# Dilated biased attention block followed by a gated convolution block, with residuals

A Trainium2 kernel in Tile, and a series of changes to it. Each change is traced through the code, then its result is given.

The kernel streams 480 weight blocks: in step n, stage loads block n + 3 through nc.sync, nc.scalar rounds it to the F32R tile hi, and nc.vector or nc.gpsimd forms the remainder lo. TensorE then multiplies each block as three products of high and low parts into the four PSUM banks of tag "acc". Blocks 0 to 319 feed the attention of eight sets of two heads, 320 to 351 its output projection and residual, 352 to 447 the gates and the 31-tap convolution, and 448 to 479 the last projection. Most other work hangs in the table steps, which each step runs after its matmuls, while run_line meters the convolution taps on nc.vector against a modelled clock of 2.64 per step. Dependencies follow the order in which the code writes accesses, and tiles of one tag hand slots on at first writes.

## The inputs

The reference program's inputs, by name, type and shape:

~~~text
x: float32 [1, 256, 2048]
norm_g: float32 [2, 2048]
rel_bias: float32 [32, 48]
a_w_in: float32 [1, 2048, 20480]
a_q_gain: float32 [1, 3, 128]
a_k_gain: float32 [1, 3, 128]
a_w_out: float32 [1, 2048, 2048]
b_w_in: float32 [1, 2048, 6144]
b_b_in: float32 [1, 6144]
b_conv_w: float32 [1, 31, 2048]
b_conv_b: float32 [1, 2048]
b_ln_g: float32 [1, 2048]
b_ln_b: float32 [1, 2048]
b_w_out: float32 [1, 2048, 2048]
b_b_out: float32 [1, 2048]
~~~

## The kernel

This version passes the check below.

~~~python
import math
from contextlib import ExitStack
import numpy as np
import concourse.bass as bass
import concourse.tile as tile
from concourse import mybir
from concourse.masks import make_identity
from concourse._compat import with_exitstack
F32 = mybir.dt.float32
F32R = mybir.dt.float32r
AF = mybir.ActivationFunctionType
ALU = mybir.AluOpType
AX = mybir.AxisListType
P = 128
D = 2048
S = 256
KT = D // P
NH = 16
NG = 3
DILATION = (1, 4, 16)
WINDOW = (128, 512, 2048)
NSET = 8
CG = 5
TAPS = 31
EPS = 1e-6
NEG = -1.0e30
N_BUCKETS = 32
MAX_DISTANCE = 2048
V_G0, V_G1, V_QG, V_KG, V_BIN = 0, 16, 32, 35, 38
V_CB, V_LG, V_LB, V_BO, V_CW = 86, 102, 118, 134, 150
V_N = V_CW + KT * TAPS
V_HEAD = V_BIN
@with_exitstack
def hybrid_kernel(ctx: ExitStack, tc: tile.TileContext, x_perm, x_nat, vecs, rel, onehot, maskrow,
                  w_in, w_out, v_in, v_out, out):
    nc = tc.nc
    cpool = ctx.enter_context(tc.tile_pool(name="cpool", bufs=1))
    wpool = ctx.enter_context(tc.tile_pool(name="wpool", bufs=5))
    bpool = ctx.enter_context(tc.tile_pool(name="bpool", bufs=1))
    dram = ctx.enter_context(tc.tile_pool(name="dram", bufs=1, space=bass.MemoryType.DRAM))
    psum = ctx.enter_context(tc.tile_pool(name="psum", bufs=1, space=bass.MemoryType.PSUM))
    ctx.enter_context(tc.manual_schedule())
    def bank(tag, name, bufs):
        return psum.tile([P, 512], F32, tag=tag, name=name, bufs=bufs)
    def acc_tile(name):
        return bank("acc", name, 4)
    def t_tile(name):
        return bank("t", name, 2)
    N_A = NSET * CG * 8
    N_WO = N_A + 2 * KT
    N_VI = N_WO + 6 * KT
    N_ALL = N_VI + 2 * KT
    LEAD = 3
    steps = {}
    def at(n, fn, *args):
        steps.setdefault(n, []).append((fn, args))
    units, z_next = [], 0
    for j in range(KT):
        units += [2 * j, 2 * j + 1]
        if j % 2 and j > 2:
            units.append(32 + z_next)
            z_next += 1
    units += [32 + j for j in range(z_next, KT)]
    def source(n):
        if n < N_A:
            return w_in[n]
        if n < N_WO:
            return w_out[n - N_A]
        if n < N_VI:
            return v_in[2 * units[(n - N_WO) // 2] + (n - N_WO) % 2]
        return v_out[n - N_VI]
    def low_engine(n):
        if n < N_WO + 6:
            return nc.vector
        if n < N_VI - 3:
            return nc.gpsimd
        return nc.vector if n % 3 == 0 else nc.gpsimd
    staged = {}
    def stage(n, parts=1):
        raw = wpool.tile([P, 1024], F32, tag="raw", name=f"raw{n}")
        hi = wpool.tile([P, 1024], F32R, tag="hi", name=f"hi{n}")
        lo = wpool.tile([P, 1024], F32R, tag="lo", name=f"lo{n}")
        for p in range(parts):
            sl = slice(p * 1024 // parts, (p + 1) * 1024 // parts)
            nc.sync.dma_start(raw[:, sl], source(n)[:, sl])
            nc.scalar.copy(hi[:, sl], raw[:, sl])
            low_engine(n).tensor_tensor(lo[:, sl], raw[:, sl], hi[:, sl].bitcast(F32), op=ALU.subtract)
        staged[n] = hi, lo
    vec = cpool.tile([P, V_N], F32, name="vec")
    ident = cpool.tile([P, P], F32, name="ident")
    ones = cpool.tile([P, 1], F32, name="ones")
    nhalf = cpool.tile([P, 4], F32, name="nhalf")
    nc.gpsimd.memset(ones, 1.0)
    nc.gpsimd.memset(nhalf, -0.5)
    def rsqrt_mean(dst, src, count, n):
        nc.gpsimd.tensor_scalar(dst, src, 1.0 / count, EPS, op0=ALU.mult, op1=ALU.add)
        nc.gpsimd.tensor_tensor(dst, dst, nhalf[:, :n], op=ALU.pow)
    xh = bpool.tile([P, KT, S], F32R, tag="xh", name="xh")
    xl = bpool.tile([P, KT, S], F32R, tag="xl", name="xl")
    yh = bpool.tile([P, NH, S], F32R, tag="yh", name="yh")
    yl = bpool.tile([P, NH, S], F32R, tag="yl", name="yl")
    ph1 = ExitStack()
    apool = ph1.enter_context(tc.tile_pool(name="apool", bufs=1))
    r0 = cpool.tile([P, 2], F32, name="r0")
    nr0 = cpool.tile([P, 2], F32, name="nr0")
    gqk = cpool.tile([P, NG], F32, name="gqk")
    ssx = apool.tile([P, S], F32, name="ssx")
    def load_x(c):
        xr = apool.tile([P, 2, S], F32, tag=("sc", "pr")[c % 2], name=f"xr{c}", bufs=2)
        nc.sync.dma_start(xr, x_perm[:, c * 2:(c + 1) * 2, :])
        if c == 0:
            nc.sync.dma_start(vec[:, :V_HEAD], vecs[:, :V_HEAD])
        for i in range(2):
            k = c * 2 + i
            g0 = vec[:, V_G0 + k:V_G0 + k + 1]
            nc.scalar.activation(xh[:, k, :], xr[:, i, :], AF.Copy, scale=g0)
            nc.vector.scalar_tensor_tensor(xl[:, k, :], xr[:, i, :], g0, xh[:, k, :].bitcast(F32),
                                           op0=ALU.mult, op1=ALU.subtract)
        sq = apool.tile([P, 2, S], F32, tag="sq", name=f"xsq{c}", bufs=2)
        nc.gpsimd.tensor_tensor(sq, xr, xr, op=ALU.mult)
        if c == 0:
            nc.gpsimd.tensor_tensor(ssx, sq[:, 0], sq[:, 1], op=ALU.add)
        else:
            nc.gpsimd.tensor_tensor(sq[:, 0], sq[:, 0], sq[:, 1], op=ALU.add)
            nc.gpsimd.tensor_tensor(ssx, ssx, sq[:, 0], op=ALU.add)
    def token_sums(ps, c0, src):
        for b in range(2):
            nc.tensor.matmul(ps[:, c0 + b:c0 + b + 1], lhsT=src[:, b * P:(b + 1) * P], rhs=ones, start=True, stop=True)
    def first_norm():
        ps = t_tile("ps_r0")
        token_sums(ps, 0, ssx)
        st = cpool.tile([P, 2], F32, name="st_r0")
        nc.vector.tensor_copy(st, ps[:, :2])
        rsqrt_mean(r0, st, D, 2)
        nc.gpsimd.tensor_scalar(nr0, r0, -1.0, 0.0, op0=ALU.mult, op1=ALU.add)
        nc.vector.scalar_tensor_tensor(gqk, vec[:, V_QG:V_QG + NG], P ** -0.5, vec[:, V_KG:V_KG + NG],
                                       op0=ALU.mult, op1=ALU.mult)
        nc.sync.dma_start(vec[:, V_HEAD:], vecs[:, V_HEAD:])
    btab = dram.tile([NH, 4096], F32, name="btab")
    brow = {}
    def bias_load(f):
        if f == 0:
            brow["rb"] = apool.tile([N_BUCKETS, NG * NH], F32, name="rb")
            nc.sync.dma_start(brow["rb"], rel)
            brow["oh"] = apool.tile([N_BUCKETS, 1024], F32, tag="bt", name="oh", bufs=2)
            brow["row"] = apool.tile([NH, 1024], F32, tag="bt", name="row", bufs=2)
        nc.sync.dma_start(brow["oh"], onehot[:, f * 1024:(f + 1) * 1024])
        nc.sync.dma_start(brow["row"], bass.AP(tensor=maskrow.tensor, offset=maskrow.offset + f * 1024,
                                               ap=[[0, NH], [1, 1024]]))
    def bias_rows(f, half):
        ps = t_tile(f"ps_b{f}_{half}")
        for g, c0, c1 in (((0, 0, 512),), ((1, 0, 256), (2, 256, 512)))[half]:
            nc.tensor.matmul(ps[:NH, c0:c1], lhsT=brow["rb"][:, g * NH:(g + 1) * NH],
                             rhs=brow["oh"][:, half * 512 + c0:half * 512 + c1], start=True, stop=True)
        row = brow["row"][:, half * 512:(half + 1) * 512]
        nc.vector.tensor_tensor(row, ps[:NH, :], row, op=ALU.add)
    def bias_store(f):
        nc.sync.dma_start(btab[:, f * 1024:(f + 1) * 1024], brow["row"])
    for f in range(4):
        at(8 + 6 * f, bias_load, f)
        at(10 + 6 * f, bias_rows, f, 0)
        at(11 + 6 * f, bias_rows, f, 1)
        at(12 + 6 * f, bias_store, f)
    biases = {}
    def load_bias(head):
        bt = apool.tile([P, 2, 512], F32, tag="bt", name=f"bt{head}", bufs=2)
        base = btab[:, :]
        for f in range(4):
            src = bass.AP(tensor=base.tensor, offset=base.offset + head * 4096 + f * 1024,
                          ap=[[1, 64], [128, 8], [1, 64]])
            p0 = (f % 2) * 64
            nc.sync.dma_start(bt[p0:p0 + 64, f // 2, :].rearrange("p (s i) -> p s i", s=8), src)
        biases[head] = bt
    acc_a = {}
    def project(n):
        hi, lo = staged.pop(n)
        cg, kc = divmod(n, 8)
        if kc == 0:
            acc_a[cg] = [acc_tile(f"acc{cg}_{b}") for b in range(2)]
        acc = acc_a[cg]
        for i in range(2):
            k = kc * 2 + i
            wh, wl = hi[:, i * 512:(i + 1) * 512], lo[:, i * 512:(i + 1) * 512]
            for b in range(2):
                sl = slice(b * P, (b + 1) * P)
                nc.tensor.matmul(acc[b], lhsT=xh[:, k, sl], rhs=wh, start=k == 0, stop=False)
                nc.tensor.matmul(acc[b], lhsT=xl[:, k, sl], rhs=wh, start=False, stop=False)
                nc.tensor.matmul(acc[b], lhsT=xh[:, k, sl], rhs=wl, start=False, stop=k == KT - 1)
    class Set:
        pass
    sets = [Set() for _ in range(NSET)]
    for hs in range(NSET):
        sets[hs].qk, sets[hs].qn, sets[hs].rq, sets[hs].pq, sets[hs].pp = {}, {}, {}, {}, {}
        sets[hs].hs = hs
    def qk_sums(hs, g):
        acc = acc_a[hs * CG + g]
        for b in range(2):
            n = f"{hs}_{g}_{b}"
            sq = apool.tile([P, 4, P], F32, tag="sq", name=f"sq{n}", bufs=2)
            nc.scalar.activation(sq, acc[b].rearrange("p (c d) -> p c d", c=4), AF.Square, scale=r0[:, b:b + 1])
            ss = apool.tile([P, 4], F32, tag="ss", name=f"ss{n}", bufs=2)
            nc.vector.tensor_reduce(ss, sq, op=ALU.add, axis=AX.X)
            rq = apool.tile([P, 4], F32, tag="rq", name=f"rq{n}", bufs=2)
            rsqrt_mean(rq, ss, P, 4)
            nc.gpsimd.tensor_scalar(rq, rq, r0[:, b:b + 1], 0.0, op0=ALU.mult, op1=ALU.add)
            sets[hs].rq[g, b] = rq
    def qk_norm(hs, g):
        acc = acc_a.pop(hs * CG + g)
        for b in range(2):
            qn = apool.tile([P, 4, P], F32, tag="qn", name=f"qn{hs}_{g}_{b}", bufs=2)
            nc.vector.tensor_tensor(qn, acc[b].rearrange("p (c d) -> p c d", c=4),
                                    sets[hs].rq[g, b][:, :, None].to_broadcast([P, 4, P]), op=ALU.mult)
            sets[hs].qn[g, b] = qn
    def qk_turn(hs, g, b):
        ps = t_tile(f"psq{hs}_{g}_{b}").rearrange("p (c d) -> p c d", c=4)
        qn = sets[hs].qn.pop((g, b))
        for c in range(4):
            nc.tensor.transpose(ps[:, c, :], qn[:, c, :], ident)
        sets[hs].pq[g, b] = ps
    def qk_split(hs, g, b):
        if b == 0:
            qh = apool.tile([P, 4, S], F32R, tag="qh", name=f"qh{hs}_{g}", bufs=3)
            ql = apool.tile([P, 4, S], F32R, tag="ql", name=f"ql{hs}_{g}", bufs=3)
            sets[hs].qk[g] = qh, ql
        qh, ql = sets[hs].qk[g]
        ps = sets[hs].pq.pop((g, b))
        sl = slice(b * P, (b + 1) * P)
        nc.scalar.copy(qh[:, 0:2, sl], ps[:, 0:2])
        nc.scalar.activation(qh[:, 2:4, sl], ps[:, 2:4], AF.Copy, scale=gqk[:, g:g + 1])
        nc.vector.tensor_tensor(ql[:, 0:2, sl], ps[:, 0:2], qh[:, 0:2, sl].bitcast(F32), op=ALU.subtract)
        nc.vector.scalar_tensor_tensor(ql[:, 2:4, sl], ps[:, 2:4], gqk[:, g:g + 1],
                                       qh[:, 2:4, sl].bitcast(F32), op0=ALU.mult, op1=ALU.subtract)
    def v_split(hs, part, width):
        acc = acc_a[hs * CG + 3 + part]
        out_ = []
        for b in range(2):
            vh = apool.tile([P, width], F32R, tag=f"vh{part}", name=f"vh{hs}_{part}_{b}", bufs=2)
            vl = apool.tile([P, width], F32R, tag=f"vl{part}", name=f"vl{hs}_{part}_{b}", bufs=2)
            nc.scalar.activation(vh, acc[b][:, :width], AF.Copy, scale=r0[:, b:b + 1])
            nc.vector.scalar_tensor_tensor(vl, acc[b][:, :width], r0[:, b:b + 1], vh.bitcast(F32),
                                           op0=ALU.mult, op1=ALU.subtract)
            out_.append((vh, vl))
        if part == 0:
            sets[hs].v01 = out_
        else:
            sets[hs].v2 = out_
    def z_take(hs):
        acc = acc_a.pop(hs * CG + 4)
        sets[hs].zs = []
        for b in range(2):
            zs = apool.tile([P, S], F32, tag="zs", name=f"zs{hs}_{b}", bufs=2)
            nc.scalar.activation(zs, acc[b][:, 256:512], AF.Copy, scale=r0[:, b:b + 1])
            sets[hs].zs.append(zs)
    def z_gate(hs):
        for b in range(2):
            zs = sets[hs].zs[b]
            e = apool.tile([P, S], F32, tag="e", name=f"e{hs}_{b}", bufs=2)
            nc.scalar.activation(e, zs, AF.Exp, scale=-1.0)
            nc.vector.tensor_scalar(e, e, 1.0, None, op0=ALU.add)
            nc.vector.reciprocal(e, e)
            nc.vector.tensor_tensor(zs, zs, e, op=ALU.mult)
    class Unit:
        pass
    def scores(u):
        u.sl = slice(u.b * P, (u.b + 1) * P)
        u.ps = bank("s", f"s{u.n}", 1)
        for g, (c0, c1, ks) in enumerate(((0, 256, slice(0, S)), (256, 384, u.sl), (384, 512, u.sl))):
            qh, ql = u.set.qk[g]
            h = u.h
            nc.tensor.matmul(u.ps[:, c0:c1], lhsT=qh[:, h, u.sl], rhs=qh[:, 2 + h, ks], start=True, stop=False)
            nc.tensor.matmul(u.ps[:, c0:c1], lhsT=qh[:, h, u.sl], rhs=ql[:, 2 + h, ks], start=False, stop=False)
            nc.tensor.matmul(u.ps[:, c0:c1], lhsT=ql[:, h, u.sl], rhs=qh[:, 2 + h, ks], start=False, stop=True)
    def softmax(u):
        sc = apool.tile([P, 512], F32, tag="sc", name=f"sc{u.n}", bufs=2)
        u.m = apool.tile([P, 4], F32, tag="m", name=f"m{u.n}", bufs=4)
        nc.vector.tensor_tensor(sc.rearrange("p (s i) -> p s i", s=8), u.ps.rearrange("p (s i) -> p s i", s=8),
                                biases[u.head][:, u.b, :].rearrange("p (s i) -> p s i", s=8)[:, :, ::-1], op=ALU.add)
        nc.vector.tensor_reduce(u.m[:, 1:2], sc, op=ALU.max, axis=AX.X, negate=True)
        u.pr = apool.tile([P, 4, P], F32, tag="pr", name=f"pr{u.n}", bufs=2)
        nc.scalar.activation(u.pr.rearrange("p a b -> p (a b)"), sc, AF.Exp, bias=u.m[:, 1:2], accum_out=u.m[:, 2:3])
    def weigh(u):
        nc.vector.reciprocal(u.m[:, 3:4], u.m[:, 2:3])
        pr = u.pr.rearrange("p a b -> p (a b)")
        nc.gpsimd.tensor_scalar(pr, pr, u.m[:, 3:4], 0.0, op0=ALU.mult, op1=ALU.add)
    def turn(u):
        u.pt = t_tile(f"pt{u.n}").rearrange("p (c q) -> p c q", c=4)
        for c in range(4):
            nc.tensor.transpose(u.pt[:, c, :], u.pr[:, c, :], ident)
    def split(u):
        if u.b == 0:
            u.set.pp[u.h] = apool.tile([P, 4, 4, P], F32R, tag="pp", name=f"pp{u.n}", bufs=1)
        pp = u.set.pp[u.h]
        hi, lo = pp[:, :, 1 + u.b, :], pp[:, :, 3 * u.b, :]
        nc.scalar.copy(hi, u.pt)
        nc.vector.tensor_tensor(lo, u.pt, hi.bitcast(F32), op=ALU.subtract)
    def values(st, h):
        pp, v01, v2 = st.pp.pop(h), st.v01, st.v2
        st.po = bank("o", f"o{st.hs}_{h}", 1)
        po = st.po
        cs = slice(h * P, (h + 1) * P)
        for i in range(2):
            vh, vl = v01[i]
            for n, (w, m) in enumerate(((vh, pp[:, i, 1:3, :]), (vh, pp[:, i, 0:4:3, :]), (vl, pp[:, i, 1:3, :]))):
                nc.tensor.matmul(po[:, P:3 * P], lhsT=w[:, cs], rhs=m, start=i == 0 and n == 0, stop=False,
                                 skip_group_check=True)
        for b in range(2):
            q0 = (1 + b) * P
            for i, ((vh, vl), col) in enumerate(((v01[b], 2 + h), (v2[b], h))):
                cs = slice(col * P, (col + 1) * P)
                nc.tensor.matmul(po[:, 2 * b * P:2 * (b + 1) * P], lhsT=vh[:, cs], rhs=pp[:, 2 + i, 2 * b:2 * b + 2, :],
                                 start=False, stop=False, skip_group_check=True)
                nc.tensor.matmul(po[:, q0:q0 + P], lhsT=vl[:, cs], rhs=pp[:, 2 + i, 1 + b, :],
                                 start=False, stop=i == 1, skip_group_check=True)
    def gated(st, h):
        po = st.po.rearrange("p (c q) -> p c q", c=4)
        xs = apool.tile([P, 2, P], F32, tag="xs", name=f"xs{st.hs}_{h}", bufs=1)
        st.y = apool.tile([P, 2, P], F32, tag="y", name=f"y{st.hs}_{h}", bufs=2)
        nc.scalar.copy(xs, po[:, 0:4:3, :])
        nc.vector.tensor_tensor(st.y, po[:, 1:3, :], xs, op=ALU.add)
        nc.vector.tensor_tensor(st.y, st.y, st.gz[:, h, :, :], op=ALU.mult)
    def y_split(st, h):
        head = 2 * st.hs + h
        src = st.y.rearrange("p b (f i) -> p (b f) i", f=2)
        hi = yh[:, head, :].rearrange("p (i f) -> p f i", f=4)
        lo = yl[:, head, :].rearrange("p (i f) -> p f i", f=4)
        nc.scalar.copy(hi, src)
        nc.vector.tensor_tensor(lo, src, hi.bitcast(F32), op=ALU.subtract)
    def z_turn(hs):
        sets[hs].pz = t_tile(f"pz{hs}").rearrange("p (h b q) -> p h b q", h=2, b=2)
        for h in range(2):
            for b in range(2):
                nc.tensor.transpose(sets[hs].pz[:, h, b, :], sets[hs].zs[b][:, h * P:(h + 1) * P], ident)
    def z_put(hs):
        sets[hs].gz = apool.tile([P, 2, 2, P], F32, tag="gz", name=f"gz{hs}", bufs=1)
        nc.scalar.copy(sets[hs].gz, sets[hs].pz)
    for hs in range(NSET):
        n0 = hs * CG * 8
        last = hs == NSET - 1
        for h in range(2):
            at(n0 + 34 + 2 * h, load_bias, 2 * hs + h)
        for g in range(NG):
            e = n0 + g * 8 + 7
            if e == 7:
                at(e + 1, first_norm)
                at(e + 2, qk_sums, hs, g)
            else:
                at(e + 1, qk_sums, hs, g)
            at(e + 3, qk_norm, hs, g)
            e += hs > 0 and g == 0
            at(e + 4, qk_turn, hs, g, 0)
            at(e + 5, qk_split, hs, g, 0)
            at(e + 5, qk_turn, hs, g, 1)
            at(e + 6, qk_split, hs, g, 1)
        at(n0 + 32, v_split, hs, 0, 512)
        e = n0 + 39
        at(e + 1 - last, v_split, hs, 1, 256)
        at(e + 1 - last, z_take, hs)
        at(e + 2, z_gate, hs)
        for i in range(4):
            u = Unit()
            u.set, u.h, u.b, u.head, u.n = sets[hs], i // 2, i % 2, 2 * hs + i // 2, f"{hs}_{i}"
            t = e + 1 + 2 * i if last else e + 3 + 3 * i
            for dt, fn in ((0, scores), (1, softmax), (2, weigh), (3, turn), (4, split)):
                at(t + dt, fn, u)
            if u.b == 1:
                at(t + 5, values, sets[hs], u.h)
                at(t + 6, gated, sets[hs], u.h)
                at(t + 7, y_split, sets[hs], u.h)
        at(e + 4 + 2 * last, z_turn, hs)
        at(e + 5 + 2 * last, z_put, hs)
    oacc = {}
    def project_out(n, n0, mh, ml, tag):
        hi, lo = staged.pop(n)
        m = n - n0
        if m < KT:
            if m == 0:
                oacc["w"] = [acc_tile(f"{tag}w{i}") for i in range(4)]
            for ct in range(8):
                acc = oacc["w"][ct // 2][:, (ct % 2) * S:(ct % 2 + 1) * S]
                wh, wl = hi[:, ct * P:(ct + 1) * P], lo[:, ct * P:(ct + 1) * P]
                nc.tensor.matmul(acc, lhsT=wh, rhs=mh[:, m, :], start=m == 0 and ct % 2 == 0, stop=False,
                                 skip_group_check=True)
                nc.tensor.matmul(acc, lhsT=wh, rhs=ml[:, m, :], start=False, stop=False, skip_group_check=True)
                nc.tensor.matmul(acc, lhsT=wl, rhs=mh[:, m, :], start=False, stop=m == KT - 1, skip_group_check=True)
                oacc[ct] = acc
        else:
            ct, half = 8 + (m - KT) // 2, m % 2
            if half == 0:
                oacc[ct] = acc_tile(f"{tag}{ct}")[:, :S]
            products(oacc[ct], hi, lo, half, mh, ml)
    def products(acc, hi, lo, half, mh, ml):
        for i in range(8):
            k = half * 8 + i
            wh, wl = hi[:, i * P:(i + 1) * P], lo[:, i * P:(i + 1) * P]
            nc.tensor.matmul(acc, lhsT=wh, rhs=mh[:, k, :], start=k == 0, stop=False)
            nc.tensor.matmul(acc, lhsT=wh, rhs=ml[:, k, :], start=False, stop=False)
            nc.tensor.matmul(acc, lhsT=wl, rhs=mh[:, k, :], start=False, stop=k == KT - 1)
    f = Set()
    def load_residual():
        f.x1 = bpool.tile([P, KT, S], F32, tag="xh", name="x1")
        for q in range(4):
            at(N_A + 1 + 2 * q, nc.sync.dma_start, f.x1[:, q * 4:(q + 1) * 4, :], x_nat[:, q * 4:(q + 1) * 4, :])
    def open_second():
        ph1.close()
        f.pool = ctx.enter_context(tc.tile_pool(name="fpool", bufs=1))
        f.hh = f.pool.tile([P, KT, S], F32R, name="hh")
        f.hl = f.pool.tile([P, KT, S], F32R, name="hl")
        f.gate = f.pool.tile([P, KT, S], F32, name="gate")
        f.d = bpool.tile([P, KT, S], F32, tag="xl", name="d")
        f.ss1 = f.pool.tile([P, S], F32, name="ss1")
        f.r1 = f.pool.tile([P, S], F32, name="r1")
        f.mu = f.pool.tile([P, S], F32, name="mu")
        f.usum = f.pool.tile([P, S], F32, name="usum")
        f.dsum = f.pool.tile([P, S], F32, name="dsum")
        f.qsum = f.pool.tile([P, S], F32, name="qsum")
    def residual(ct):
        nc.vector.tensor_tensor(f.x1[:, ct, :], oacc.pop(ct), f.x1[:, ct, :], op=ALU.add)
    def square_sum(ct):
        if ct == 0:
            nc.scalar.activation(f.ss1, f.x1[:, ct, :], AF.Square)
            return
        sq = f.pool.tile([P, S], F32, tag="sq1", name=f"sq1_{ct}", bufs=2)
        nc.scalar.activation(sq, f.x1[:, ct, :], AF.Square)
        (nc.vector if ct == KT - 1 else nc.gpsimd).tensor_tensor(f.ss1, f.ss1, sq, op=ALU.add)
    def h_split(ct):
        g1 = vec[:, V_G1 + ct:V_G1 + ct + 1]
        nc.scalar.activation(f.hh[:, ct, :], f.x1[:, ct, :], AF.Copy, scale=g1)
        nc.vector.scalar_tensor_tensor(f.hl[:, ct, :], f.x1[:, ct, :], g1, f.hh[:, ct, :].bitcast(F32),
                                       op0=ALU.mult, op1=ALU.subtract)
    at(N_A, load_residual)
    at(N_A + 14, open_second)
    for ct in range(KT):
        if ct < 8:
            at(N_A + KT - 1, residual, ct)
            at(N_A + KT + ct // 2, h_split, ct)
            at(N_A + KT + ct // 2, square_sum, ct)
        else:
            e = N_A + KT + 2 * (ct - 8) + 1
            at(e, residual, ct)
            at(e, h_split, ct)
            at(e, square_sum, ct)
    def spread(ps, c0, col):
        for b in range(2):
            nc.tensor.matmul(ps[:, c0 + b * P:c0 + (b + 1) * P], lhsT=col[:, b:b + 1].to_broadcast([P, P]), rhs=ident,
                             start=True, stop=True)
    def r1_sums():
        f.ps = acc_tile("ps_r1")
        token_sums(f.ps, 0, f.ss1)
        st = f.pool.tile([P, 2], F32, name="st_r1")
        nc.vector.tensor_copy(st, f.ps[:, :2])
        f.rc = f.pool.tile([P, 2], F32, name="rc_r1")
        rsqrt_mean(f.rc, st, D, 2)
    def r1_spread():
        spread(f.ps, S, f.rc)
        nc.scalar.copy(f.r1, f.ps[:, S:2 * S])
    at(N_WO, r1_sums)
    at(N_WO + 1, r1_spread)
    bacc_ = {}
    def project_b(n):
        hi, lo = staged.pop(n)
        i, half = divmod(n - N_WO, 2)
        if half == 0:
            bacc_[units[i]] = acc_tile(f"b{units[i]}")[:, :S]
        products(bacc_[units[i]], hi, lo, half, f.hh, f.hl)
    line = []
    HALF_J = 6
    clock = [0.0]
    def busy(us):
        clock[0] += us
    def run_line(now):
        clock[0] = max(clock[0], now)
        while line and clock[0] < now + 2.64:
            cost, fn, args = line.pop(0)[1:]
            fn(*args)
            busy(cost)
    def glu_gate(j):
        f.tg = f.pool.tile([P, S], F32, tag="tg", name=f"tg{j}", bufs=2)
        nc.vector.tensor_tensor(f.tg, bacc_.pop(2 * j + 1), f.r1, op=ALU.mult)
        bg = V_BIN + 16 + j
        nc.scalar.activation(f.tg, f.tg, AF.Sigmoid, bias=vec[:, bg:bg + 1])
        busy(0.34)
    def glu_value(j):
        f.ta = f.pool.tile([P, S], F32, tag="ta", name=f"ta{j}", bufs=2)
        nc.vector.tensor_tensor(f.ta, bacc_.pop(2 * j), f.r1, op=ALU.mult)
        busy(0.34)
    def glu(j):
        u = f.pool.tile([P, TAPS - 1 + S], F32, tag="u", name=f"u{j}", bufs=3)
        nc.gpsimd.memset(u[:, :TAPS - 1], 0.0)
        nc.vector.scalar_tensor_tensor(u[:, TAPS - 1:], f.ta, vec[:, V_BIN + j:V_BIN + j + 1], f.tg,
                                       op0=ALU.add, op1=ALU.mult)
        busy(0.4)
        if j == 0:
            conv_line(j, u)
        else:
            at(f.n + 1, conv_line, j, u)
    def conv_line(j, u):
        c = []
        cw = V_CW + j * TAPS
        before = [i for i, x in enumerate(line) if x[0] == ("merge", j - 2)]
        first = (("first", j), 0.0, conv_first, (j, u, cw, c))
        if before:
            line.insert(before[0] + 1, first)
        else:
            conv_first(j, u, cw, c)
        for t in range(2, TAPS):
            line.append((("tap", j), 0.4, conv_tap, (u, cw, c, t)))
        line.append((("merge", j), 0.7, conv_merge, (j, c)))
    def conv_first(j, u, cw, c):
        tags = (("s", "o"), ("t", "t"))[j % 2]
        c += [bank(tags[i], f"c{j}_{i}", 2 if tags[i] == "t" else 1)[:, :S] for i in range(2)]
        nc.scalar.activation(c[0], u[:, 0:S], AF.Identity, scale=vec[:, cw:cw + 1], bias=vec[:, V_CB + j:V_CB + j + 1])
        nc.scalar.activation(c[1], u[:, 1:1 + S], AF.Copy, scale=vec[:, cw + 1:cw + 2])
    def conv_tap(u, cw, c, t):
        nc.vector.scalar_tensor_tensor(c[t % 2], u[:, t:t + S], vec[:, cw + t:cw + t + 1], c[t % 2],
                                       op0=ALU.mult, op1=ALU.add)
    def conv_merge(j, c):
        half = f.pool.tile([P, S], F32, tag="half", name=f"half{j}", bufs=2)
        if j <= HALF_J:
            nc.scalar.copy(half, c[1])
        else:
            nc.vector.tensor_tensor(half, c[1], f.mu, op=ALU.subtract)
        nc.vector.tensor_tensor(f.d[:, j, :], c[0], half, op=ALU.add)
        if j == 0:
            nc.gpsimd.tensor_copy(f.usum, f.d[:, 0, :])
        elif j < HALF_J:
            nc.gpsimd.tensor_tensor(f.usum, f.usum, f.d[:, j, :], op=ALU.add)
            if j == HALF_J - 1:
                at(f.n + 2, mid_sums)
                at(f.n + 4, mid_spread)
        elif j == HALF_J:
            nc.vector.tensor_tensor(f.d[:, :j + 1, :], f.d[:, :j + 1, :], f.mu[:, None, :].to_broadcast([P, j + 1, S]),
                                    op=ALU.subtract)
            busy(2.2)
            at(f.n + 1, gather, 0)
            at(f.n + 2, gather, j)
            for i in range(1, j):
                at(f.n + 2 + 4 * i, gather, i)
        else:
            gather(j)
            if j == KT - 1:
                at(f.n + 1, ln_sums)
    def mid_sums():
        f.ps = acc_tile("ps_mid")
        token_sums(f.ps, 0, f.usum)
        f.mc = f.pool.tile([P, 2], F32, name="mc")
        nc.vector.tensor_scalar(f.mc, f.ps[:, :2], 1.0 / (HALF_J * P), None, op0=ALU.mult)
    def mid_spread():
        spread(f.ps, S, f.mc)
        nc.scalar.copy(f.mu, f.ps[:, S:2 * S])
    def gather(j):
        d = f.d[:, j, :]
        eng = nc.vector if j == KT - 1 else nc.gpsimd
        if j == 0:
            nc.scalar.activation(f.qsum, d, AF.Square)
            return
        sq = f.pool.tile([P, S], F32, tag="sq1", name=f"lsq{j}", bufs=2)
        nc.scalar.activation(sq, d, AF.Square)
        eng.tensor_tensor(f.qsum, f.qsum, sq, op=ALU.add)
        if j == HALF_J:
            nc.gpsimd.tensor_copy(f.dsum, d)
        elif j > HALF_J:
            eng.tensor_tensor(f.dsum, f.dsum, d, op=ALU.add)
    def ln_sums():
        f.ps = acc_tile("ps_ln")
        token_sums(f.ps, 0, f.dsum)
        token_sums(f.ps, 2, f.qsum)
        st = f.pool.tile([P, 4], F32, name="st_ln")
        nc.vector.tensor_scalar(st, f.ps[:, :4], 1.0 / D, None, op0=ALU.mult)
        vv = f.pool.tile([P, 2], F32, name="vv")
        nc.vector.tensor_tensor(vv, st[:, :2], st[:, :2], op=ALU.mult)
        nc.vector.tensor_tensor(vv, st[:, 2:4], vv, op=ALU.subtract)
        f.rn = f.pool.tile([P, 4], F32, name="rn")
        rsqrt_mean(f.rn[:, :2], vv, 1, 2)
        nc.vector.scalar_tensor_tensor(f.rn[:, 2:4], st[:, :2], -1.0, f.rn[:, :2], op0=ALU.mult, op1=ALU.mult)
        at(f.n + 2, ln_spread)
    def ln_spread():
        ps = t_tile("ps_rn")
        spread(ps, 0, f.rn[:, 0:2])
        spread(ps, S, f.rn[:, 2:4])
        f.rnb = f.pool.tile([P, 2, S], F32, name="rnb")
        nc.scalar.copy(f.rnb.rearrange("p a b -> p (a b)"), ps)
        f.bh = bpool.tile([P, KT, S], F32R, tag="yh", name="bh")
        f.bl = bpool.tile([P, KT, S], F32R, tag="yl", name="bl")
        for q in range(KT // 2):
            t = max(f.n + 1 + q, N_VI + 2 * q - 8)
            for dt, fn in enumerate((norm, norm_silu, norm_gate, norm_high, norm_low)):
                at(t + dt, fn, q)
    def norm(q):
        js = slice(2 * q, 2 * q + 2)
        uq = f.d[:, js, :]
        for i in range(2):
            nc.vector.tensor_tensor(uq, uq, f.rnb[:, i:i + 1, :].to_broadcast([P, 2, S]), op=(ALU.mult, ALU.add)[i])
    def norm_silu(q):
        for j in (2 * q, 2 * q + 1):
            nc.scalar.activation(f.d[:, j, :], f.d[:, j, :], AF.Silu, scale=vec[:, V_LG + j:V_LG + j + 1],
                                 bias=vec[:, V_LB + j:V_LB + j + 1])
    def norm_gate(q):
        js = slice(2 * q, 2 * q + 2)
        nc.vector.tensor_tensor(f.d[:, js, :], f.d[:, js, :], f.gate[:, js, :], op=ALU.mult)
    def norm_high(q):
        js = slice(2 * q, 2 * q + 2)
        nc.scalar.copy(f.bh[:, js, :], f.d[:, js, :])
    def norm_low(q):
        js = slice(2 * q, 2 * q + 2)
        nc.vector.tensor_tensor(f.bl[:, js, :], f.d[:, js, :], f.bh[:, js, :].bitcast(F32), op=ALU.subtract)
    def z_scale(j):
        nc.vector.tensor_tensor(f.gate[:, j, :], bacc_.pop(32 + j), f.r1, op=ALU.mult)
        busy(0.34)
    def z_silu(j):
        nc.scalar.activation(f.gate[:, j, :], f.gate[:, j, :], AF.Silu, bias=vec[:, V_BIN + 32 + j:V_BIN + 33 + j])
    def add_bias(j):
        nc.scalar.activation(f.x1[:, j, :], f.x1[:, j, :], AF.Identity, bias=vec[:, V_BO + j:V_BO + j + 1])
    glu_end = 0
    for i, un in enumerate(units):
        e = N_WO + 2 * i + 1
        if un >= 32:
            at(e + (i < len(units) - 1), z_scale, un - 32)
        elif un % 2 == 0:
            at(e + 1, glu_value, un // 2)
        else:
            late = 0 if un == 1 else 1
            at(e + late, glu_gate, un // 2)
            at(e + late + 1, glu, un // 2)
            glu_end = e + late + 1
    for i, un in enumerate(units):
        e = N_WO + 2 * i + 1
        if un >= 32:
            j = un - 32
            at(max(e + 2, glu_end + 2 + j // 2), z_silu, j)
    for j in range(KT):
        at(N_WO + 12 + 3 * j, add_bias, j)
    def store(ct):
        o = f.pool.tile([P, S], F32, tag="ob", name=f"ob{ct}", bufs=8)
        nc.vector.tensor_tensor(o, oacc.pop(ct), f.x1[:, ct, :], op=ALU.add)
        if ct == KT - 1:
            nc.sync.dma_start(out[ct], o)
        else:
            at(f.n + 1, nc.sync.dma_start, out[ct], o)
    for ct in range(KT):
        if ct < 8:
            at(N_VI + KT - 1, store, ct)
        else:
            at(N_VI + KT + 2 * (ct - 8) + 1, store, ct)
    load_x(0)
    stage(0, 2)
    make_identity(nc, ident)
    for n in range(1, LEAD):
        load_x(n)
        stage(n)
    for n in range(N_ALL):
        f.n = n
        if n + LEAD < N_ALL:
            if n + LEAD < 8:
                load_x(n + LEAD)
            stage(n + LEAD)
        if n < N_A:
            project(n)
        elif n < N_WO:
            project_out(n, N_A, yh, yl, "wo")
        elif n < N_VI:
            project_b(n)
        else:
            project_out(n, N_VI, f.bh, f.bl, "vo")
        for fn, args in steps.pop(n, ()):
            fn(*args)
        if N_WO <= n:
            run_line(2.64 * (n - N_WO))
def _bucket(dist):
    half = N_BUCKETS // 2
    d = np.maximum(dist, 1).astype(np.float32)
    ratio = np.log(d / np.float32(half)).astype(np.float32) / np.float32(math.log(MAX_DISTANCE / half))
    large = half + (ratio * np.float32(N_BUCKETS - half)).astype(np.int32)
    return np.where(dist < half, dist, np.minimum(large, N_BUCKETS - 1))
def _bias_constants():
    onehot = np.zeros((N_BUCKETS, 4, 8, 128), np.float32)
    mask = np.full((4, 8, 128), NEG, np.float32)
    for f in range(4):
        for s in range(8):
            g = 0 if s < 4 else 1 if s < 6 else 2
            fk = s if s < 4 else 2 * (f // 2) + s % 2
            dil, win = DILATION[g], WINDOW[g]
            for j in range(127):
                dist = 4 * (j - 63) + f - fk
                if dist >= 0 and dist % dil == 0 and dist <= win:
                    mask[f, s, j] = 0.0
                    onehot[int(_bucket(np.array(dist))), f, s, j] = 1.0
    return onehot.reshape(N_BUCKETS, 4096), mask.reshape(1, 4096)
def _tiles(w):
    c = w.shape[1] // P
    return w.reshape(2, 8, P, c, P).transpose(3, 0, 2, 1, 4).reshape(c, 2, P, 1024)
def _out_chunks(w):
    rows = w[:, :1024].reshape(KT, P, 1024)
    return np.concatenate([rows, _tiles(w[:, 1024:]).reshape(KT, P, 1024)])
def kernel(**inputs):
    import concourse.bacc as _bacc
    import concourse.tile as _tile
    from concourse.bass_utils import run_bass_kernel_spmd as _run
    a = {k: np.asarray(v) for k, v in inputs.items()}
    x = a["x"][0]
    arrays = {}
    arrays["x_perm"] = x.reshape(64, 4, KT, P).transpose(3, 2, 1, 0).reshape(P, KT, S)
    arrays["x_nat"] = x.reshape(S, KT, P).transpose(2, 1, 0)
    def cols(v):
        return v.reshape(-1, P).T
    arrays["vecs"] = np.concatenate([
        cols(a["norm_g"][0]), cols(a["norm_g"][1]), a["a_q_gain"][0].T, a["a_k_gain"][0].T,
        cols(a["b_b_in"][0]), cols(a["b_conv_b"][0]), cols(a["b_ln_g"][0]), cols(a["b_ln_b"][0]),
        cols(a["b_b_out"][0]),
        a["b_conv_w"][0].reshape(TAPS, KT, P).transpose(2, 1, 0).reshape(P, KT * TAPS)], axis=1)
    arrays["rel"] = a["rel_bias"]
    arrays["onehot"], arrays["maskrow"] = _bias_constants()
    w = a["a_w_in"][0].reshape(D, 10, NSET, 2 * P)
    order = [0, 1, 3, 4, 6, 7, 2, 5, 8, 9]
    w = np.stack([w[:, o] for o in order], axis=2)
    w = w.reshape(8, 2, P, NSET, CG, 512).transpose(3, 4, 0, 2, 1, 5)
    arrays["w_in"] = w.reshape(NSET * CG * 8, P, 1024)
    arrays["w_out"] = _out_chunks(a["a_w_out"][0])
    vi = a["b_w_in"][0].reshape(D, 3, KT, P)
    ag = vi[:, :2].transpose(0, 2, 1, 3).reshape(D, 2 * D)
    arrays["v_in"] = _tiles(np.concatenate([ag, vi[:, 2].reshape(D, D)], axis=1)).reshape(96, P, 1024)
    arrays["v_out"] = _out_chunks(a["b_w_out"][0])
    arrays = {k: np.ascontiguousarray(v) for k, v in arrays.items()}
    nc = _bacc.Bacc("TRN2", target_bir_lowering=False, num_devices=1)
    args = [nc.dram_tensor(k, v.shape, mybir.dt.from_np(v.dtype), kind="ExternalInput").ap() for k, v in arrays.items()]
    args.append(nc.dram_tensor("out_t", (KT, P, S), F32, kind="ExternalOutput").ap())
    with _tile.TileContext(nc) as tc:
        hybrid_kernel(tc, *args)
    r = _run(nc, [arrays], core_ids=[0])
    got = np.asarray(r.results[0]["out_t"])
    return np.ascontiguousarray(got.reshape(D, S).T)[None]
~~~

## The check

Each version is built for the chip and then run in the instruction-level simulator with its race detector on. The run must end, and the outputs must be finite and agree with the reference within bounds. A version can fail by a data race (a PSUM bank conflict among them), a semaphore race, a deadlock, NaN or inf, wrong values, a read of memory that it has not written, or a refusal by the build. The simulator fills memory that was never written with NaN and refuses most reads of bytes that still belong to an earlier tile. Tile gives a tile its slot at its first write; tiles of one tag take their slots in the order in which the code first writes them, while other ready work may be reordered; a deadlock over slots is found when the kernel is built.

## Change 1, to the kernel above

~~~diff
--- before.py
+++ after.py
@@ -107,11 +107,16 @@
     ssx = apool.tile([P, S], F32, name="ssx")
     def load_x(c):
         xr = apool.tile([P, 2, S], F32, tag=("sc", "pr")[c % 2], name=f"xr{c}", bufs=2)
-        nc.sync.dma_start(xr, x_perm[:, c * 2:(c + 1) * 2, :])
         if c == 0:
+            nc.sync.dma_start(xr[:, 0:1], x_perm[:, 0:1, :])
             nc.sync.dma_start(vec[:, :V_HEAD], vecs[:, :V_HEAD])
+        else:
+            nc.sync.dma_start(xr, x_perm[:, c * 2:(c + 1) * 2, :])
         for i in range(2):
             k = c * 2 + i
+            if k == 1:
+                stage(0, 2)
+                nc.sync.dma_start(xr[:, 1:2], x_perm[:, 1:2, :])
             g0 = vec[:, V_G0 + k:V_G0 + k + 1]
             nc.scalar.activation(xh[:, k, :], xr[:, i, :], AF.Copy, scale=g0)
             nc.vector.scalar_tensor_tensor(xl[:, k, :], xr[:, i, :], g0, xh[:, k, :].bitcast(F32),
@@ -123,6 +128,12 @@
         else:
             nc.gpsimd.tensor_tensor(sq[:, 0], sq[:, 0], sq[:, 1], op=ALU.add)
             nc.gpsimd.tensor_tensor(ssx, ssx, sq[:, 0], op=ALU.add)
+    def warm_up():
+        ps = t_tile("ps_warm")
+        for i in range(16):
+            nc.tensor.transpose(ps[:, (i % 4) * P:(i % 4 + 1) * P], ident, ident)
+        e = cpool.tile([P, 4], F32, name="e_warm")
+        nc.scalar.activation(e, nhalf, AF.Exp)
     def token_sums(ps, c0, src):
         for b in range(2):
             nc.tensor.matmul(ps[:, c0 + b:c0 + b + 1], lhsT=src[:, b * P:(b + 1) * P], rhs=ones, start=True, stop=True)
~~~

The change splits the first load of xr in two, calls stage(0, 2) inside load_x between the halves, keeps the later stage(0, 2) call, and defines warm_up. Two things are to be checked: whether the wpool slots and staged[0] serve project correctly when block 0 is staged twice, and whether every read of xr[:, 1:2] follows the transfer that fills it.

Each wpool tag has 5 slots. The call inside load_x writes copy one of block 0, the later `stage(0, 2)` writes copy two, and blocks 1, 2 and 3 take the remaining slots. Block 4, staged in step 1, takes the slots of copy one, whose only readers are the nc.scalar copy and the subtraction inside stage. Block 5, staged in step 2, takes those of copy two, read by project(0) in step 0. From there block b follows block b − 5 in its slots. `staged[n] = hi, lo` leaves copy two in staged[0]; its two parts cover columns 0:512 and 512:1024 of w_in[0], so project(0) reads complete tiles.

Only c = 0 has k == 1. The transfer into xr[:, 1:2] is written before the activation and subtraction of k = 1, and the gpsimd square of all of xr comes after the loop. Before it, only xr[:, 0, :] is read. The Trainium skill, "DMA: Bandwidth & Descriptors", says data has landed once the full semaphore increment arrives, which those readers wait for. warm_up has no caller.

Verdict: it passes the check.

Result: the version passed the check.

## Change 2, to the kernel above

~~~diff
--- before.py
+++ after.py
@@ -57,7 +57,7 @@
     units, z_next = [], 0
     for j in range(KT):
         units += [2 * j, 2 * j + 1]
-        if j % 2 and j > 2:
+        if j % 2 and z_next < 8:
             units.append(32 + z_next)
             z_next += 1
     units += [32 + j for j in range(z_next, KT)]
@@ -538,7 +538,7 @@
         else:
             gather(j)
             if j == KT - 1:
-                at(f.n + 1, ln_sums)
+                at(f.n + 2, ln_sums)
     def mid_sums():
         f.ps = acc_tile("ps_mid")
         token_sums(f.ps, 0, f.usum)
@@ -574,6 +574,7 @@
         nc.vector.scalar_tensor_tensor(f.rn[:, 2:4], st[:, :2], -1.0, f.rn[:, :2], op0=ALU.mult, op1=ALU.mult)
         at(f.n + 2, ln_spread)
     def ln_spread():
+        print("ln_spread", f.n, N_VI)
         ps = t_tile("ps_rn")
         spread(ps, 0, f.rn[:, 0:2])
         spread(ps, S, f.rn[:, 2:4])
~~~

The change places the first z unit earlier in units, schedules ln_sums one step later, and prints the step at which ln_spread runs. Two things are to be checked: whether norm_high and norm_low fill each slice of f.bh and f.bl before project_out reads it, and whether glu_gate, glu_value and z_scale free each "acc" bank before a later accumulator needs it.

With a z unit after j = 1, line is empty when step 368 begins, and conv_line(2) starts there with the clock raised to 42.24. It does not fall behind its step again before the last conv_merge. Each j costs 29 × 0.4 + 0.7 = 12.3, so the last conv_merge is popped at 42.24 + 14 × 12.3 − 0.7 + 2.2 + 13 × 0.74 + 12 × 0.34 + 11 × 0.34 = 233.38. That lies between 2.64 × 88 and 2.64 × 89: step 440.

ln_sums follows in 442 and ln_spread in 444, which requests f.bh under "yh" without writing it. For q = 0, t = max(445, 440) = 445, so norm_high(0) stands in 448 and norm_low(0) in 449. In step 448 project_out runs before steps.pop(n), and its first matmul reads mh[:, 0, :] while the slot still holds yh. f.bl is unwritten too, but the second matmul is its first reader.

Each project_b accumulator is read at most one step after its second half, so at most two of the four "acc" banks are held by them and later ones find room. The break is at f.bh.

Verdict: it reads memory that it has not written, or goes out of bounds.

Result: the version read memory that it had not written, or went out of bounds.

~~~text
RuntimeError: Attempt to read data for sbuf tensor bh_13364 (id: 1998) accessed memory that's potentially conflicting with
  - yh_79 (line 100, id: 12)
~~~

## Change 3, to the kernel above

~~~diff
--- before.py
+++ after.py
@@ -399,7 +399,7 @@
     def load_residual():
         f.x1 = bpool.tile([P, KT, S], F32, tag="xh", name="x1")
         for q in range(4):
-            at(N_A + 1 + 2 * q, nc.sync.dma_start, f.x1[:, q * 4:(q + 1) * 4, :], x_nat[:, q * 4:(q + 1) * 4, :])
+            nc.sync.dma_start(f.x1[:, q * 4:(q + 1) * 4, :], x_nat[:, q * 4:(q + 1) * 4, :])
     def open_second():
         ph1.close()
         f.pool = ctx.enter_context(tc.tile_pool(name="fpool", bufs=1))
~~~

The change makes load_residual issue its four x_nat transfers into f.x1 at once, in step N_A, instead of over later steps. Two things are to be checked: whether the first write of f.x1 into the "xh" slot follows every read of xh by project, and whether those transfers wait for nothing that depends on a later transfer on the nc.sync queue.

xh and f.x1 share tag "xh" of bpool, which has one slot. xh is read by the xl subtraction of load_x, whose last call is in step 4, and by project, whose last call is project(319) in step 319. load_residual hangs in step N_A = 320, after project_out(320), which reads yh and yl. The first x_nat transfer is f.x1's first write, so it takes the slot after the last read of xh. The four transfers fill separate quarters, and residual first reads f.x1 in step 335.

The transfers wait on nc.sync for the matmuls of project(319). Those need weight blocks up to 319, whose transfers were queued by step 316. Their "acc" banks come from the accumulators that qk_norm(7, 2) read in step 306, and the last load_bias stands in 316. Block 323 is queued at the head of step 320, before load_residual. Behind the four transfers stand block 324 and later ones, first multiplied in step 324. Everything waited for is therefore already ahead on the queue, and no circle forms.

Verdict: it passes the check.

Result: the version passed the check.
